# A change to a kernel

A Trainium2 kernel in Tile. Each change is traced through the code before it is run; then its result is given, and at the end why.

## The inputs

From the reference program:

~~~python
D_MODEL = 1024
BATCH = 1
SEQ = 1024
DEPTH = 2
HEAD_DIM = 64
A_HEADS = 4
A_QK_DIM = HEAD_DIM // 2
B_HEADS = 6
B_PATTERNS = ((128, 1), (512, 4), (2048, 16))
C_HEADS = 6
C_KV_HEADS = 2
C_HALF_WINDOW = 128
C_BLOCK = 128
Q_BLOCK = 128
N_ATTN_HEADS = A_HEADS + B_HEADS + C_HEADS
FFN_HIDDEN = -(-(8 * D_MODEL) // (3 * 256)) * 256
LN_EPS = 1e-5
NEG = -1e30
A_Q = A_HEADS * 2 * A_QK_DIM
A_K = A_HEADS * 2 * A_QK_DIM
A_V = A_HEADS * HEAD_DIM
B_Q = B_HEADS * HEAD_DIM
B_K = B_HEADS * HEAD_DIM
B_V = B_HEADS * HEAD_DIM
C_Q = C_HEADS * HEAD_DIM
C_K = C_KV_HEADS * HEAD_DIM
C_V = C_KV_HEADS * HEAD_DIM
IN_SPLITS = (A_Q, A_K, A_V, B_Q, B_K, B_V, C_Q, C_K, C_V)
IN_WIDTH = A_Q + A_K + A_V + B_Q + B_K + B_V + C_Q + C_K + C_V
VALUE_SLOTS = (2, 5, 8)
kernel_name = "hybrid_diff_dilated_swa_deepnorm_encoder"
_drawn_inputs = setup_inputs
def setup_inputs(seed: int = 0) -> dict:
    key = jax.random.key(seed)
    ks = jax.random.split(key, 13)
    beta = (8 * DEPTH) ** -0.25
    f32 = jnp.float32
    x = jax.random.normal(ks[0], (BATCH, SEQ, D_MODEL), f32)
    c = jax.random.normal(ks[1], (BATCH, D_MODEL), f32)
    w_ada = jax.random.normal(ks[2], (DEPTH, D_MODEL, 6 * D_MODEL), f32) * (0.1 * D_MODEL ** -0.5)
    b_ada = 0.02 * jax.random.normal(ks[3], (DEPTH, 6 * D_MODEL), f32)
    col_scale = np.ones((IN_WIDTH,), np.float32)
    off = 0
    for i, w in enumerate(IN_SPLITS):
        if i in VALUE_SLOTS:
            col_scale[off:off + w] = beta
        off += w
    w_in = jax.random.normal(ks[4], (DEPTH, D_MODEL, IN_WIDTH), f32) * (D_MODEL ** -0.5) * jnp.asarray(col_scale)
    lam = 0.1 * jax.random.normal(ks[5], (DEPTH, 4, A_QK_DIM), f32)
    subln_g = 1.0 + 0.02 * jax.random.normal(ks[6], (DEPTH, HEAD_DIM), f32)
    sink = 0.5 * jax.random.normal(ks[7], (DEPTH, C_HEADS), f32)
    w_out = jax.random.normal(ks[8], (DEPTH, D_MODEL, D_MODEL), f32) * (D_MODEL ** -0.5) * beta
    ln_g = 1.0 + 0.02 * jax.random.normal(ks[9], (DEPTH, 2, D_MODEL), f32)
    ln_b = 0.02 * jax.random.normal(ks[10], (DEPTH, 2, D_MODEL), f32)
    w_gu = jax.random.normal(ks[11], (DEPTH, D_MODEL, 2 * FFN_HIDDEN), f32) * (D_MODEL ** -0.5) * beta
    w_down = jax.random.normal(ks[12], (DEPTH, FFN_HIDDEN, D_MODEL), f32) * (FFN_HIDDEN ** -0.5) * beta
    return {"x": x, "c": c, "w_ada": w_ada, "b_ada": b_ada, "w_in": w_in, "lam": lam,
            "subln_g": subln_g, "sink": sink, "w_out": w_out, "ln_g": ln_g, "ln_b": ln_b,
            "w_gu": w_gu, "w_down": w_down}
def setup_inputs(seed=0):
    import zlib
    import numpy as np
    out = dict(_drawn_inputs(seed))
    spreads = {}
    factors = {'b_ada': 2.805, 'subln_g': 8.0, 'sink': 28.276}
    for name, (base, spread) in spreads.items():
        noise = np.random.default_rng([zlib.crc32(name.encode()), seed]).standard_normal(out[name].shape)
        drawn = base * np.exp(spread * noise) if base else spread * noise
        out[name] = __import__('jax').numpy.asarray(drawn.astype(out[name].dtype))
    for name, factor in factors.items():
        out[name] = (out[name] * factor).astype(out[name].dtype)
    return out
~~~

## The kernel

This version passes the check below. Parts that the changes do not touch are left out, as marked.

~~~python
import math
from contextlib import ExitStack
import numpy as np
import concourse.bass as bass
import concourse.tile as tile
from concourse import mybir
F32 = mybir.dt.float32
F32R = mybir.dt.float32r
F16 = mybir.dt.float16
BF16 = mybir.dt.bfloat16
I32 = mybir.dt.int32
AF = mybir.ActivationFunctionType
ALU = mybir.AluOpType
PSUM = bass.MemoryType.PSUM
DRAM = bass.MemoryType.DRAM
T = 1024
D = 1024
P = 128
NCH = 8
FH = 2816
NF = FH // P
DEPTH = 2
EPS = 1e-5
ALPHA = (2 * DEPTH) ** 0.25
BIG = 1e30
SLOPES = [float(np.float32(2.0 ** (-8.0 * i / 16))) for i in range(1, 17)]
SL_C = SLOPES[:6]
SL_A = SLOPES[6:10]
SL_B = SLOPES[10:]
C_ID, C_QS, C_BLK, C_D, C_DC = 0, 128, 136, 138, 138 + 1920
# ... lines 31 to 33 left out
C_ALL = C_I2 + 512
def const_table():
    p = np.arange(P)[:, None]
    t = np.zeros((P, C_ALL), np.float32)
    t[:, C_ID:C_ID + P] = np.eye(P)
# ... lines 39 to 41 left out
    for j in range(3):
        for r in range(2):
            t[64 * r:64 * r + 64, C_QS + 2 + j] = -(64 ** -0.5) / SL_B[2 * j + r]
            t[64 * r:64 * r + 64, C_QS + 5 + j] = -(64 ** -0.5) / SL_C[2 * j + r]
    t[:64, C_BLK] = 1.0 / 64
    t[64:, C_BLK + 1] = 1.0 / 64
    t[:, C_D:C_D + 1920] = np.abs(np.arange(1920)[None] - 896 - p)
    d = np.abs(p + 128 - np.arange(384)[None])
    t[:, C_DC:C_DC + 384] = np.where(d <= 128, d, BIG)
    d = np.abs(p + 64 - np.arange(256)[None])
    t[:, C_D1:C_D1 + 256] = np.where(d <= 64, d, BIG)
    for jt in range(2):
        d = np.abs(p + 128 * jt - np.arange(256)[None])
        n = (d <= 64).astype(int) + (d % 4 == 0)
        t[:, C_D23 + 256 * jt:C_D23 + 256 * jt + 256] = np.where(n > 0, 4.0 * d, BIG)
        t[:, C_I2 + 256 * jt:C_I2 + 256 * jt + 256] = n == 2
    return t
class Trunk:
    def __init__(self, ctx, tc, x, c, w_ada, b_ada, w_in, lam, subln_g, sink, w_out, ln_g, ln_b, w_gu, w_down, ct, out):
# ... lines 61 to 64 left out
        pool = lambda n, **k: ctx.enter_context(tc.tile_pool(name=n, bufs=1, **k))
        self.cp = pool("const")
        self.sb = pool("work")
        self.reg = None
        self.ps = pool("ps", space=PSUM)
        self.dr = pool("scratch", space=DRAM)
        self.n = 0
        self.pending = []
    BUFS = dict(H=16, O=16, X=8, E=3, raw=3, wh=2, wl=2, ST=4, BE=8, tab=1, V1=2, V2=2, bias=1, S=2, TA=2, MM=2)
    def t(self, tag, shape=(P, 1024), dt=F32):
        self.n += 1
        pool = self.ps if tag in ("S", "TA", "MM") else self.reg if tag in ("H", "BE", "tab", "V1", "V2", "bias") else self.sb
        return pool.tile(list(shape), dt, tag=tag, name=f"{tag}_{self.n}", bufs=self.BUFS[tag])
    def region(self):
        if self.reg is not None:
            self.reg.release()
        self.n += 1
        self.reg = self.tc.alloc_tile_pool(name=f"reg{self.n}", bufs=1, side="right", reuse_waits="tile")
    def small(self, shape, tag, bufs=2, dt=F32):
        self.n += 1
        return self.sb.tile(list(shape), dt, tag=tag, name=f"{tag}_{self.n}", bufs=bufs)
    def const(self, shape, name, dt=F32):
        return self.cp.tile(list(shape), dt, tag=name, name=name)
    def split(self, hi, lo, src):
        self.nc.scalar.copy(hi, src)
        self.nc.vector.tensor_tensor(out=lo, in0=src, in1=hi.bitcast(F32), op=ALU.subtract)
    def setup(self):
# ... lines 92 to 105 left out
        nc.sync.dma_start(crow, self.c.rearrange("o (k p) -> (o k) p", p=P))
        ps = self.t("MM", (P, 512))
        nc.tensor.transpose(ps[:, :NCH], crow, self.ident[:NCH, :NCH])
        self.csil = self.const([P, NCH], "csil")
        nc.scalar.activation(self.csil, ps[:, :NCH], AF.Silu)
        self.vec, self.der, self.lamneg, self.sinkb, self.subg = [], [], [], [], []
        for l in range(DEPTH):
            rows = self.t("E", (80, P))
            nc.sync.dma_start(rows[0:48], self.b_ada[l].rearrange("(j p) -> j p", p=P))
            nc.sync.dma_start(rows[48:64], self.ln_g[l].rearrange("i (k p) -> (i k) p", p=P))
            nc.sync.dma_start(rows[64:80], self.ln_b[l].rearrange("i (k p) -> (i k) p", p=P))
            ps = self.t("MM", (P, 512))
            nc.tensor.transpose(ps[:, :80], rows, self.ident[:80, :80])
            v = self.const([P, 80], f"vec{l}")
            nc.vector.tensor_copy(v, ps[:, :80])
            self.vec.append(v)
            self.der.append(self.const([P, 48], f"der{l}"))
            linit = 0.8 - 0.6 * math.exp(-0.3 * l)
            g0 = self.const([P, 1], f"subg{l}")
# ... lines 125 to 144 left out
            self.lamneg.append(ln)
    def mod_block(self, l, b, tag="ST"):
        nc = self.nc
        acc = self.t(tag, (P, 512))
        for k in range(NCH):
            raw = self.t(tag, (P, 512))
            nc.sync.dma_start(raw, self.w_ada[l, k * P:(k + 1) * P, b * 512:(b + 1) * 512])
            if k == 0:
                nc.vector.tensor_scalar(out=acc, in0=raw, scalar1=self.csil[:, 0:1], scalar2=None, op0=ALU.mult)
            else:
                nc.vector.scalar_tensor_tensor(out=acc, in0=raw, scalar=self.csil[:, k:k + 1], in1=acc, op0=ALU.mult, op1=ALU.add)
        self.pending.append((l, b, acc))
    def mod_finish(self):
        for a in self.pending:
            self.mod_columns(*a)
        self.pending = []
    def mod_columns(self, l, b, acc):
        nc = self.nc
        ps = self.t("MM", (P, 512))
# ... lines 164 to 173 left out
    def load_w(self, src, kt):
        nc = self.nc
        wh, wl = self.t("wh", dt=F32R), self.t("wl", dt=F32R)
        for k in range(0, kt, 4):
            n = min(4, kt - k)
            raw = self.t("raw", (P, 512))
            nc.sync.dma_start(raw[:, :n * P].rearrange("p (k m) -> p k m", m=P), src[k * P:(k + n) * P].rearrange("(k p) m -> p k m", p=P))
            with self.tc.high_priority():
                self.split(wh[:, k * P:(k + n) * P], wl[:, k * P:(k + n) * P], raw[:, :n * P])
        return [a[:, :kt * P].rearrange("p (k m) -> p k m", m=P) for a in (wh, wl)]
    def proj(self, ps, w, a, half):
        nc = self.nc
        wh, wl = w
        sl = slice(half * 512, half * 512 + 512)
        n = len(a)
        for k, (ah, al) in enumerate(a):
            nc.tensor.matmul(ps, wh[:, k], ah[:, sl], start=k == 0, stop=False)
            nc.tensor.matmul(ps, wh[:, k], al[:, sl], start=False, stop=False)
            nc.tensor.matmul(ps, wl[:, k], ah[:, sl], start=False, stop=k == n - 1)
    def rsqrt(self, v, w):
        nc = self.nc
        y = self.small([P, w], "rsy", 2)
        nc.vector.tensor_scalar(out=y.bitcast(I32), in0=v.bitcast(I32), scalar1=-0.5, scalar2=1597463007.0, op0=ALU.mult, op1=ALU.add)
        for _ in range(3):
            a = self.small([P, w], "rsa", 2)
            nc.vector.tensor_tensor(out=a, in0=y, in1=y, op=ALU.mult)
            nc.vector.scalar_tensor_tensor(out=a, in0=a, scalar=-0.5, in1=v, op0=ALU.mult, op1=ALU.mult)
            z = self.small([P, w], "rsy", 2)
            nc.vector.scalar_tensor_tensor(out=z, in0=a, scalar=1.5, in1=y, op0=ALU.add, op1=ALU.mult)
            y = z
        return y
    def modulate(self, X, H, l, b, half):
        nc = self.nc
        sl = slice(half * 512, half * 512 + 512)
        d = self.der[l]
        for k in range(NCH):
            h = self.t("ST", (P, 512))
            nc.gpsimd.tensor_scalar(out=h, in0=X[k][:, sl], scalar1=d[:, (b + 1) * 8 + k:(b + 1) * 8 + k + 1],
                                    scalar2=d[:, b * 8 + k:b * 8 + k + 1], op0=ALU.mult, op1=ALU.add)
            self.split(H[k][0][:, sl], H[k][1][:, sl], h)
    def add_sum(self, acc, X, d, half):
        sl = slice(half * 512, half * 512 + 512)
        if d == 1:
            acc.append(self.t("ST", (P, 512)))
            self.nc.gpsimd.tensor_tensor(out=acc[0], in0=X[0][:, sl], in1=X[1][:, sl], op=ALU.add)
        elif d > 1:
            self.nc.gpsimd.tensor_tensor(out=acc[0], in0=acc[0], in1=X[d][:, sl], op=ALU.add)
    def layer_norm(self, X, l, i, half, acc):
        nc = self.nc
        sl = slice(half * 512, half * 512 + 512)
        gv = self.vec[l][:, 48 + 8 * i:56 + 8 * i]
        bv = self.vec[l][:, 64 + 8 * i:72 + 8 * i]
        mean = self.t("S", (P, 512))
        nc.tensor.matmul(mean, self.mean1.to_broadcast([P, P]), acc[0], start=True, stop=True)
        sums = []
        for k in (0, 4, 1, 5, 2, 6, 3, 7):
            nc.vector.tensor_tensor(out=X[k][:, sl], in0=X[k][:, sl], in1=mean, op=ALU.subtract)
            sq = self.t("ST", (P, 512))
            nc.scalar.activation(sq, X[k][:, sl], AF.Square)
            if k % 4 == 0:
                sums.append(sq)
            else:
                g = k // 4
                (nc.vector if g else nc.gpsimd).tensor_tensor(out=sums[g], in0=sums[g], in1=sq, op=ALU.add)
        var = self.t("S", (P, 512))
        for b in range(4):
            for g in range(2):
                nc.tensor.matmul(var[:, b:b + 1], sums[g][:, b * P:(b + 1) * P], self.mean1[:, 0:1], start=g == 0, stop=g == 1)
        v = self.small([P, 4], "var")
        nc.vector.tensor_scalar(out=v, in0=var[:, :4], scalar1=EPS / ALPHA ** 2, scalar2=None, op0=ALU.add)
        r = self.rsqrt(v, 4)
        rb = self.t("S", (P, 512))
        for b in range(4):
            nc.tensor.matmul(rb[:, b * P:(b + 1) * P], r[:, b:b + 1].to_broadcast([P, P]), self.ident, start=True, stop=True)
        for k in range(NCH):
            xs = X[k][:, sl]
            nc.vector.scalar_tensor_tensor(out=xs, in0=xs, scalar=gv[:, k:k + 1], in1=rb, op0=ALU.mult, op1=ALU.mult)
            nc.scalar.activation(xs, xs, AF.Identity, bias=bv[:, k:k + 1])
    def group_a(self, l, H, outs):
# ... lines 253 to 261 left out
        keep = self.dr.tile([4, 2, P, T], F32, name=f"ka{self.n}", tag=f"ka{self.n}")
        VT = [[self.t("O", dt=F32R).rearrange("p (b h c) -> p b h c", b=4, h=2) for _ in range(2)] for _ in range(2)]
        for half in range(2):
# ... lines 265 to 292 left out
        for j in range(2):
            V = VT[j]
            stacks = []
            for m in range(4):
                Q, K = self.t("X", dt=F32R), self.t("X", dt=F32R)
# ... lines 298 to 303 left out
            for r in range(2):
                a = 2 * j + r
                m_a = SL_A[a]
                for g in range(4):
                    pt = [[self.t("O", dt=F32R).rearrange("p (k q) -> p k q", q=256) for _ in range(2)] for _ in range(2)]
                    for qi in range(2):
# ... lines 310 to 312 left out
                        for m in range(2):
                            Q, K = stacks[2 * r + m]
                            S = self.t("S")
# ... lines 316 to 349 left out
            for half in range(2):
# ... lines 351 to 367 left out
                self.split(oh[:, sl], ol[:, sl], raw[:, sl])
    def project_bc(self, l, H, kqk, kv):
        nc = self.nc
        for j in (9, 12, 13, 0, 3, 6, 10, 1, 4, 7, 11, 2, 5, 8):
            yield
            wt = self.load_w(self.w_in[l][:, 768 + j * P:768 + (j + 1) * P], NCH)
            q = self.qs[:, 2 + j:3 + j] if j < 3 else self.qs[:, j - 4:j - 3] if 9 <= j < 12 else None
            for half in range(2):
                sl = slice(half * 512, half * 512 + 512)
                ps = self.t("MM", (P, 512))
                self.proj(ps, wt, H, half)
                if 6 <= j < 9 or j == 13:
                    jv = 3 if j == 13 else j - 6
                    vt, vs = self.t("ST", (P, 512)), self.t("ST", (P, 512))
                    nc.scalar.copy(vt, ps)
                    ps = self.t("MM", (P, 512))
                    for b in range(4):
                        nc.tensor.transpose(ps[:, b * P:(b + 1) * P], vt[:, b * P:(b + 1) * P], self.ident)
                    nc.scalar.copy(vs, ps)
                    nc.sync.dma_start(kv[jv, sl].rearrange("(b p) f -> p b f", p=P), vs.rearrange("p (b f) -> p b f", f=P))
                    continue
                jq = j if j < 6 else j - 3
                hi, lo = self.t("ST", (P, 512), F32R), self.t("ST", (P, 512), F32R)
                if q is not None:
                    nc.scalar.mul(hi, ps, q)
                    nc.vector.scalar_tensor_tensor(out=lo, in0=ps, scalar=q, in1=hi.bitcast(F32), op0=ALU.mult, op1=ALU.subtract)
                else:
                    self.split(hi, lo, ps)
                nc.sync.dma_start(kqk[jq, 0, :, sl], hi.bitcast(F32))
                nc.sync.dma_start(kqk[jq, 1, :, sl], lo.bitcast(F32))
    def fetch(self, src, tag="X"):
        t = self.t(tag)
        self.nc.sync.dma_start(t, src)
        return t
    def stack_q(self, src, r, tag):
        out = []
        for u in range(2):
            t = self.t(tag, dt=F32R)
            self.nc.sync.dma_start(t.bitcast(F32), src[u, 64 * r:64 * r + 64].rearrange("(o p) t -> o p t", o=1).to_broadcast([2, 64, T]))
            out.append(t)
        return out
    def stack_k(self, src, r, tag):
        t = self.t(tag, dt=F32R)
        self.nc.sync.dma_start(t.bitcast(F32), src[:, 64 * r:64 * r + 64])
        return t
    def scores(self, out, Q, K):
        self.nc.tensor.matmul(out, Q[0], K, start=True, stop=False)
        self.nc.tensor.matmul(out, Q[1], K, start=False, stop=True)
    def transpose_pv(self, av, e, blocks, r, flip, opened=False, last=False):
        nc = self.nc
        ps = self.t("TA", (P, 512))
        pt = self.t("ST", (P, 512))
        for b, (v, c0, c1) in enumerate(blocks):
            nc.tensor.transpose(ps[:c1 - c0, b * P:b * P + P], e[:, c0:c1], self.ident)
        cp = nc.scalar.copy if flip else nc.vector.tensor_copy
        if all(c1 - c0 == P for _, c0, c1 in blocks):
            cp(pt[:, :len(blocks) * P], ps[:, :len(blocks) * P])
        else:
            for b, (v, c0, c1) in enumerate(blocks):
                cp(pt[:c1 - c0, b * P:b * P + P], ps[:c1 - c0, b * P:b * P + P])
        for b, (v, c0, c1) in enumerate(blocks):
            kk = slice(0, c1 - c0)
            nc.tensor.matmul(av, v[kk], pt[kk, b * P:b * P + P], start=b == 0 and not opened,
                             stop=b == len(blocks) - 1 and (last or not opened))
    def groups_bc(self, l, kqk, kv):
        nc = self.nc
        tab = self.t("tab", (P, 1664))
        nc.sync.dma_start(tab, self.ct[:, C_DC:C_DC + 1664])
        self.dc, self.d1, self.d23, self.i2 = tab[:, 0:384], tab[:, 384:640], tab[:, 640:1152], tab[:, 1152:1664]
        vc = self.fetch(kv[3].rearrange("(b p) f -> p b f", p=P)).rearrange("p (b f) -> p b f", f=P)
        kc, V = {}, {}
        O = [(self.t("O", dt=F32R), self.t("O", dt=F32R)) for _ in range(6)]
        S = {}
        for h in range(8):
            if h >= 2:
                self.b_values(l, h - 2, V[(h - 2) // 2], O[(h - 2) // 2], *S[h - 2])
            if h < 6:
                if h % 2 == 0:
                    V[h // 2] = self.b_load(kv[h // 2])
                S[h] = self.b_scores(l, h, kqk)
                if l == 0:
                    self.mod_finish()
                    self.mod_block(0, 4 + h, "raw")
                    if h == 5:
                        self.mod_finish()
                        self.mod_block(0, 10, "raw")
            if 1 <= h < 7:
                self.c_head(l, h - 1, kqk, kc, vc, O[3 + (h - 1) // 2])
        if l == 0:
            self.mod_finish()
            self.mod_block(0, 11, "raw")
            self.mod_finish()
        return O
    def c_head(self, l, h, kqk, kc, vc, O):
        nc = self.nc
        j, r, kv, m_h = h // 2, h % 2, h // 3, SL_C[h]
        fr = slice(64 * r, 64 * r + 64)
        if kv not in kc:
            kc[kv] = self.stack_k(kqk[9], kv, "X")
        Q = self.stack_q(kqk[6 + j], r, "E")
        mn, ls = self.small([P, 8], "Cmn"), self.small([P, 8], "Cls")
        sk, rc = self.small([P, 8], "Csk"), self.small([P, 8], "Crc")
        nsk = self.small([P, 1], "Cns")
        nc.vector.tensor_scalar(out=nsk, in0=self.sinkb[l][:, h:h + 1], scalar1=-1.0, scalar2=None, op0=ALU.mult)
        for half in range(2):
            av = self.t("MM", (P, 512))
            es = []
            for i2 in (2 * half, 2 * half + 1):
                S = self.t("S").rearrange("p (u k) -> p u k", u=2)
                e = self.t(("wh", "wl")[i2 % 2], (P, 2, 384))
                es.append(e)
                for u in range(2):
                    i = i2 * 2 + u
                    k0, k1 = max(0, i - 1) * P, min(8, i + 2) * P
                    c0 = k0 - (i - 1) * P
                    cs = slice(c0, c0 + k1 - k0)
                    self.scores(S[:, u, cs], [q[:, i * P:(i + 1) * P] for q in Q], kc[kv][:, k0:k1])
                    nc.vector.tensor_tensor_reduce(out=e[:, u, cs], in0=S[:, u, cs], in1=self.dc[:, cs], op0=ALU.add, op1=ALU.min,
                                                   scale=m_h, scalar=nsk, accum_out=mn[:, i:i + 1])
                    nc.scalar.activation(e[:, u, cs], e[:, u, cs], AF.Exp, bias=mn[:, i:i + 1], scale=-1.0, accum_out=ls[:, i:i + 1])
            ii = slice(4 * half, 4 * half + 4)
            nc.scalar.activation(sk[:, ii], mn[:, ii], AF.Exp, bias=self.sinkb[l][:, h:h + 1])
            nc.vector.tensor_tensor(out=sk[:, ii], in0=sk[:, ii], in1=ls[:, ii], op=ALU.add)
            nc.vector.reciprocal(rc[:, ii], sk[:, ii])
            for i in range(4 * half, 4 * half + 4):
                e = es[i // 2 - 2 * half][:, i % 2]
                bl = [b for b in range(3) if 0 <= i - 1 + b < 8]
                cs = slice(bl[0] * P, bl[-1] * P + P)
                nc.gpsimd.tensor_scalar(out=e[:, cs], in0=e[:, cs], scalar1=rc[:, i:i + 1], scalar2=1.0, op0=ALU.mult, op1=ALU.mult)
                self.transpose_pv(av[fr, (i % 4) * P:(i % 4 + 1) * P], e,
                                  [(vc[:, i - 1 + b, 64 * kv:64 * kv + 64], b * P, b * P + P) for b in bl], r, i % 2)
            sl = slice(half * 512, half * 512 + 512)
            self.split(O[0][fr, sl], O[1][fr, sl], av[fr])
    def b_load(self, kv):
        nc = self.nc
        V1 = self.t("V1", (P, 9, P))
        nc.sync.dma_start(V1[0:64, 0], kv[0:64])
        nc.sync.dma_start(V1[:, 1:8], kv[64:960].rearrange("(b p) f -> p b f", p=P))
        nc.sync.dma_start(V1[0:64, 8], kv[960:1024])
        V2 = self.t("V2", (P, 2, 4, P))
        for jt in range(2):
            nc.sync.dma_start(V2[:, jt], kv[512 * jt:512 * jt + 512].rearrange("(p c) f -> p c f", c=4))
        return V1, V2
    def b_scores(self, l, h, kqk):
        nc = self.nc
        j, r, m_h = h // 2, h % 2, SL_B[h]
        own = self.small([P, 2, 8, 2], "Bst", 3)
        Q = self.stack_q(kqk[j], r, "X")
        K = self.stack_k(kqk[3 + j], r, "X")
        qc = [q.rearrange("f (j p c) -> f c j p", j=2, c=4) for q in Q]
        kcl = K.rearrange("f (j c) -> f c j", c=4)
        bias = self.t("bias", (P, 512))
        nc.vector.scalar_tensor_tensor(out=bias, in0=self.i2, scalar=-math.log(2.0) / m_h, in1=self.d23, op0=ALU.mult, op1=ALU.add)
        E1, E2 = [], []
        for g in range(2):
            S = self.t("S").rearrange("p (u k) -> p u k", u=4)
            e = self.t("BE").rearrange("p (u k) -> p u k", u=4)
            E1.append(e)
            for u in range(4):
                i = 4 * g + u
                k0, k1 = max(0, i * P - 64), min(T, i * P + 192)
                cs = slice(k0 - i * P + 64, k1 - i * P + 64)
                self.scores(S[:, u, cs], [q[:, i * P:(i + 1) * P] for q in Q], K[:, k0:k1])
                nc.vector.tensor_tensor_reduce(out=e[:, u, cs], in0=S[:, u, cs], in1=self.d1[:, cs], op0=ALU.add, op1=ALU.min,
                                               scale=m_h, scalar=BIG, accum_out=own[:, 0, i, 0:1])
                nc.scalar.activation(e[:, u, cs], e[:, u, cs], AF.Exp, bias=own[:, 0, i, 0:1], scale=-1.0, accum_out=own[:, 0, i, 1:2])
        for jt in range(2):
            S = self.t("S").rearrange("p (u k) -> p u k", u=4)
            e = self.t("BE").rearrange("p (u k) -> p u k", u=4)
            E2.append(e)
            for c in range(4):
                u = 4 * jt + c
                self.scores(S[:, c], [q[:, c, jt] for q in qc], kcl[:, c])
                nc.vector.tensor_tensor_reduce(out=e[:, c], in0=S[:, c], in1=bias[:, jt * 256:jt * 256 + 256], op0=ALU.add, op1=ALU.min,
                                               scale=m_h, scalar=BIG, accum_out=own[:, 1, u, 0:1])
                nc.scalar.activation(e[:, c], e[:, c], AF.Exp, bias=own[:, 1, u, 0:1], scale=-1.0, accum_out=own[:, 1, u, 1:2])
        oth = self.small([P, 2, 8, 2], "Bso", 3)
        ex = self.dr.tile([2, T, 2], F32, name=f"bx{l}{h}", tag=f"bx{l}{h}")
        nat = lambda s: ex[s].rearrange("(i p) s -> p i s", p=P)
        cls = lambda s, jt: ex[s, 512 * jt:512 * jt + 512].rearrange("(p c) s -> p c s", c=4)
        nc.sync.dma_start(nat(0), own[:, 0])
        for jt in range(2):
            nc.sync.dma_start(cls(1, jt), own[:, 1, 4 * jt:4 * jt + 4])
        nc.sync.dma_start(oth[:, 0], nat(1))
        for jt in range(2):
            nc.sync.dma_start(oth[:, 1, 4 * jt:4 * jt + 4], cls(0, jt))
        return E1, E2, own, oth
    def b_values(self, l, h, V, O, E1, E2, own, oth):
        nc = self.nc
        V1, V2 = V
        r = h % 2
        fr = slice(64 * r, 64 * r + 64)
        a, b = own, oth
        M = self.small([P, 2, 8], "BM", 1)
        nc.vector.tensor_tensor(out=M, in0=a[:, :, :, 0], in1=b[:, :, :, 0], op=ALU.min)
        w = self.small([P, 2, 2, 8], "Bw", 1)
        nc.vector.tensor_tensor(out=w[:, 0], in0=M, in1=a[:, :, :, 0], op=ALU.subtract)
        nc.vector.tensor_tensor(out=w[:, 1], in0=M, in1=b[:, :, :, 0], op=ALU.subtract)
        nc.scalar.activation(w, w, AF.Exp)
        t1, t2 = self.small([P, 2, 8], "Bt1", 1), self.small([P, 2, 8], "Bt2", 1)
        nc.vector.tensor_tensor(out=t1, in0=w[:, 0], in1=a[:, :, :, 1], op=ALU.mult)
        nc.vector.tensor_tensor(out=t2, in0=w[:, 1], in1=b[:, :, :, 1], op=ALU.mult)
        nc.vector.tensor_tensor(out=t1, in0=t1, in1=t2, op=ALU.add)
        nc.vector.reciprocal(t2, t1)
        fac = self.small([P, 2, 8], "Bf")
        nc.vector.tensor_tensor(out=fac, in0=t2, in1=w[:, 0], op=ALU.mult)
        for half in range(2):
            sl = slice(half * 512, half * 512 + 512)
            av = self.t("MM", (P, 512))
            nc.tensor.matmul(av[fr], self.zero, self.zero[:, 0:1].to_broadcast([1, 512]), start=True, stop=False)
            cls = av[fr].rearrange("f (p c) -> f c p", c=4)
            for lay in (0, 1):
                for q in range(4):
                    i = 4 * half + q
                    e = (E2 if lay else E1)[half][:, q]
                    c0, c1 = (0, 256) if lay else (64 if i == 0 else 0, 192 if i == 7 else 256)
                    nc.gpsimd.tensor_scalar(out=e[:, c0:c1], in0=e[:, c0:c1], scalar1=fac[:, lay, i:i + 1], scalar2=1.0, op0=ALU.mult, op1=ALU.mult)
                    vs = [V2[:, 0, q, fr], V2[:, 1, q, fr]] if lay else [V1[:, i, fr], V1[:, i + 1, fr]]
                    self.transpose_pv(cls[:, q] if lay else av[fr, q * P:(q + 1) * P], e, [(vs[0], c0, 128), (vs[1], 128, c1)], r, q % 2, True, lay == 1 and q == 3)
            self.split(O[0][fr, sl], O[1][fr, sl], av[fr])
    def residual(self, X, l, b, d, half, ps):
        sl = slice(half * 512, half * 512 + 512)
        self.nc.vector.scalar_tensor_tensor(out=X[d][:, sl], in0=ps, scalar=self.der[l][:, b * 8 + d:b * 8 + d + 1], in1=X[d][:, sl], op0=ALU.mult, op1=ALU.add)
    def new_h(self):
        return [(self.t("H", dt=F32R), self.t("H", dt=F32R)) for _ in range(NCH)]
    def gate(self, l, f, H, halves, sg, hid):
        nc = self.nc
        wg = self.load_w(self.w_gu[l][:, f * P:(f + 1) * P], NCH)
        for half in halves:
            ps = self.t("MM", (P, 512))
            self.proj(ps, wg, H, half)
            nc.scalar.activation(sg[:, half * 512:half * 512 + 512], ps, AF.Silu)
        wu = self.load_w(self.w_gu[l][:, FH + f * P:FH + (f + 1) * P], NCH)
        for half in halves:
            sl = slice(half * 512, half * 512 + 512)
            ps = self.t("TA", (P, 512))
            self.proj(ps, wu, H, half)
            nc.vector.tensor_tensor(out=sg[:, sl], in0=ps, in1=sg[:, sl], op=ALU.mult)
            self.split(hid[0][:, sl], hid[1][:, sl], sg[:, sl])
    def down(self, l, fs, hid, X, halves, acc=None):
        for d in range(NCH):
            wd = self.load_w(self.w_down[l][fs[0] * P:(fs[-1] + 1) * P, d * P:(d + 1) * P], len(fs))
            for half in halves:
                S = self.t("S", (P, 512))
                self.proj(S, wd, hid, half)
                self.residual(X, l, 5, d, half, S)
                if acc is not None:
                    self.add_sum(acc, X, d, half)
    GROUPS = ((0, 4), (4, 8), (8, 11), (11, 14), (14, 18), (18, 22))
    def ffn(self, l, X, H, norm):
        groups = [list(range(a, b)) for a, b in self.GROUPS]
        new = lambda: (self.t("O", dt=F32R), self.t("O", dt=F32R))
        for n, fs in enumerate(groups):
            last = n == len(groups) - 1
            hid = [new() for _ in fs]
            if n == 0 or last:
                for half in range(2):
                    for f, h in zip(fs, hid):
                        self.gate(l, f, H, (half,), self.t("E"), h)
                    if last:
                        if half:
                            norm[1]()
                        acc = []
                        self.down(l, fs, hid, X, (half,), acc)
                        norm[0](half, acc)
                if not last:
                    self.down(l, fs, hid, X, (0, 1))
            else:
                for f, h in zip(fs, hid):
                    self.gate(l, f, H, (0, 1), self.t("E"), h)
                self.mod_finish()
                self.down(l, fs, hid, X, (0, 1))
            if l + 1 < DEPTH and n < 4:
                for b in range(3 * n, min(12, 3 * n + 3)):
                    self.mod_block(l + 1, b)
    def output(self, X, half):
        nc = self.nc
        for i in range(4 * half, 4 * half + 4):
            o = self.t("O")
            for kh in range(2):
                ps = self.t("TA", (P, 512))
                for b in range(4):
                    k = kh * 4 + b
                    nc.tensor.transpose(ps[:, b * P:(b + 1) * P], X[k][:, i * P:(i + 1) * P], self.ident)
                (nc.scalar.copy if kh else nc.vector.tensor_copy)(o[:, kh * 512:kh * 512 + 512], ps)
            nc.sync.dma_start(self.out[0, i * P:(i + 1) * P, :], o)
    def run(self):
        nc = self.nc
        self.setup()
        X = [self.t("X") for _ in range(NCH)]
        for i in range(NCH):
            st = self.t("O")
            nc.sync.dma_start(st, self.x[0, i * P:(i + 1) * P, :])
            for kh in range(2):
                ps = self.t("TA", (P, 512))
                for b in range(4):
                    k = kh * 4 + b
                    nc.tensor.transpose(ps[:, b * P:(b + 1) * P], st[:, k * P:(k + 1) * P], self.ident)
                for b in range(4):
                    k = kh * 4 + b
                    (nc.scalar.copy if b % 2 else nc.vector.tensor_copy)(X[k][:, i * P:(i + 1) * P], ps[:, b * P:(b + 1) * P])
        for b in (2, 3, 0, 1):
            self.mod_block(0, b)
            self.mod_finish()
        self.region()
        H = self.new_h()
        for half in range(2):
            self.modulate(X, H, 0, 0, half)
        for l in range(DEPTH):
            xk = self.dr.tile([NCH, P, T], F32, name=f"xk{l}", tag=f"xk{l}")
            for k in range(NCH):
                nc.sync.dma_start(xk[k], X[k])
            O = []
            kqk = self.dr.tile([10, 2, P, T], F32, name=f"kqk{l}", tag=f"kqk{l}")
            kv = self.dr.tile([4, T, P], F32, name=f"kv{l}", tag=f"kv{l}")
            ga, gb = self.group_a(l, H, O), self.project_bc(l, H, kqk, kv)
            for u, _ in enumerate(ga):
                if u % 7 in (0, 2, 4):
                    next(gb, None)
            for _ in gb:
                pass
            self.region()
            O += self.groups_bc(l, kqk, kv)
            X = [self.fetch(xk[k], "X") for k in range(NCH)]
            self.region()
            H = self.new_h()
            for half in range(2):
                acc = []
                for d in range(NCH):
                    wt = self.load_w(self.w_out[l][:, d * P:(d + 1) * P], NCH)
                    ps = self.t("MM", (P, 512))
                    self.proj(ps, wt, O, half)
                    self.residual(X, l, 2, d, half, ps)
                    self.add_sum(acc, X, d, half)
                self.layer_norm(X, l, 0, half, acc)
                self.modulate(X, H, l, 3, half)
            last = l + 1 == DEPTH
            nxt = []
            def norm_half(half, acc):
                self.layer_norm(X, l, 1, half, acc)
                if last:
                    self.output(X, half)
                elif half:
                    self.modulate(X, nxt, l + 1, 0, half)
            def switch():
                if not last:
                    self.region()
                    nxt.extend(self.new_h())
                    self.modulate(X, nxt, l + 1, 0, 0)
            self.ffn(l, X, H, (norm_half, switch))
            H = nxt
        self.reg.release()
def trunk(tc, *args):
    with ExitStack() as ctx:
        Trunk(ctx, tc, *args).run()
_INS = ["x", "c", "w_ada", "b_ada", "w_in", "lam", "subln_g", "sink", "w_out", "ln_g", "ln_b", "w_gu", "w_down"]
def kernel(**inputs):
    import concourse.bacc as _bacc
    from concourse.bass_utils import run_bass_kernel_spmd as _run
    nc = _bacc.Bacc("TRN2", target_bir_lowering=False, num_devices=1)
    arrays, args = {}, []
    for name in _INS:
        a = np.ascontiguousarray(inputs[name])
        arrays[f"in_{name}"] = a
        args.append(nc.dram_tensor(f"in_{name}", a.shape, mybir.dt.from_np(a.dtype), kind="ExternalInput").ap())
    ct = const_table()
    arrays["in_ct"] = ct
    args.append(nc.dram_tensor("in_ct", ct.shape, F32, kind="ExternalInput").ap())
    args.append(nc.dram_tensor("out_0", (1, T, D), F32, kind="ExternalOutput").ap())
    with tile.TileContext(nc) as tc:
        trunk(tc, *args)
    r = _run(nc, [arrays], core_ids=[0])
    return r.results[0]["out_0"]
~~~

## The check

Each version is built for the chip and then run in the instruction-level simulator with its race detector on. The run must end, and the outputs must be finite and agree with the reference within bounds. A version can fail by a data race, a semaphore race, a deadlock, NaN or inf, wrong values, a read of memory that it has not written, or a refusal by the build. The simulator fills memory that was never written with NaN and refuses most reads of bytes that still belong to an earlier tile. Tile gives a tile its slot at its first write; tiles of one tag take their slots in the order in which the code first writes them, while other ready work may be reordered; a deadlock over slots is found when the kernel is built.

## Change 1, to the kernel above

~~~diff
--- before.py
+++ after.py
@@ -65,21 +65,29 @@
         pool = lambda n, **k: ctx.enter_context(tc.tile_pool(name=n, bufs=1, **k))
         self.cp = pool("const")
         self.sb = pool("work")
-        self.reg = None
+        self.reg = self.psr = None
         self.ps = pool("ps", space=PSUM)
         self.dr = pool("scratch", space=DRAM)
         self.n = 0
         self.pending = []
-    BUFS = dict(H=16, O=16, X=8, E=3, raw=3, wh=2, wl=2, ST=4, BE=8, tab=1, V1=2, V2=2, bias=1, S=2, TA=2, MM=2)
+    BUFS = dict(H=16, O=16, X=8, E=3, raw=3, wh=2, wl=2, ST=4, BE=8, tab=1, V1=2, V2=2, bias=1, TA=2, MM=2)
     def t(self, tag, shape=(P, 1024), dt=F32):
         self.n += 1
-        pool = self.ps if tag in ("S", "TA", "MM") else self.reg if tag in ("H", "BE", "tab", "V1", "V2", "bias") else self.sb
+        if tag in ("S", "AV"):
+            return self.psr.tile(list(shape), dt, tag=tag, name=f"{tag}_{self.n}", bufs=self.banks[tag])
+        pool = self.ps if tag in ("TA", "MM") else self.reg if tag in ("H", "BE", "tab", "V1", "V2", "bias") else self.sb
         return pool.tile(list(shape), dt, tag=tag, name=f"{tag}_{self.n}", bufs=self.BUFS[tag])
     def region(self):
         if self.reg is not None:
             self.reg.release()
         self.n += 1
         self.reg = self.tc.alloc_tile_pool(name=f"reg{self.n}", bufs=1, side="right", reuse_waits="tile")
+    def psum(self, **banks):
+        if self.psr is not None:
+            self.psr.release()
+        self.n += 1
+        self.banks = banks
+        self.psr = self.tc.alloc_tile_pool(name=f"psr{self.n}", bufs=1, space=PSUM, reuse_waits="tile")
     def small(self, shape, tag, bufs=2, dt=F32):
         self.n += 1
         return self.sb.tile(list(shape), dt, tag=tag, name=f"{tag}_{self.n}", bufs=bufs)
@@ -435,69 +443,97 @@
         nc.sync.dma_start(tab, self.ct[:, C_DC:C_DC + 1664])
         self.dc, self.d1, self.d23, self.i2 = tab[:, 0:384], tab[:, 384:640], tab[:, 640:1152], tab[:, 1152:1664]
         vc = self.fetch(kv[3].rearrange("(b p) f -> p b f", p=P)).rearrange("p (b f) -> p b f", f=P)
-        kc, V = {}, {}
-        O = [(self.t("O", dt=F32R), self.t("O", dt=F32R)) for _ in range(6)]
-        S = {}
-        for h in range(8):
-            if h >= 2:
-                self.b_values(l, h - 2, V[(h - 2) // 2], O[(h - 2) // 2], *S[h - 2])
-            if h < 6:
+        kc, V, O, st = {}, {}, {}, {}
+        def pair(j):
+            if j not in O:
+                O[j] = (self.t("O", dt=F32R), self.t("O", dt=F32R))
+            return O[j]
+        def scores():
+            for h in range(6):
                 if h % 2 == 0:
                     V[h // 2] = self.b_load(kv[h // 2])
-                S[h] = self.b_scores(l, h, kqk)
-                if l == 0:
-                    self.mod_finish()
-                    self.mod_block(0, 4 + h, "raw")
-                    if h == 5:
-                        self.mod_finish()
-                        self.mod_block(0, 10, "raw")
-            if 1 <= h < 7:
-                self.c_head(l, h - 1, kqk, kc, vc, O[3 + (h - 1) // 2])
-        if l == 0:
-            self.mod_finish()
-            self.mod_block(0, 11, "raw")
-            self.mod_finish()
-        return O
-    def c_head(self, l, h, kqk, kc, vc, O):
-        nc = self.nc
-        j, r, kv, m_h = h // 2, h % 2, h // 3, SL_C[h]
-        fr = slice(64 * r, 64 * r + 64)
+                yield from self.b_scores(l, h, kqk, st)
+        def values():
+            for h in range(6):
+                yield from self.b_values(l, h, V[h // 2], pair(h // 2), *st.pop(h))
+        def chead():
+            prev = None
+            for h in range(6):
+                for half in range(2):
+                    if half == 0:
+                        c = self.c_setup(l, h, kqk, kc)
+                    cur = self.c_values(l, h, c, half, vc, pair(3 + h // 2))
+                    for i in range(4 * half, 4 * half + 4):
+                        self.c_scores(h, c, i, kc)
+                        if prev is not None:
+                            next(prev)
+                        yield
+                    prev = cur
+            for _ in prev:
+                yield
+        bs, bv, ch = scores(), values(), chead()
+        live = True
+        n = 0
+        while live:
+            live = False
+            for start, g in ((self.LAG, bv), (0, bs), (self.CLAG, ch)):
+                if n < start:
+                    live = True
+                elif next(g, self) is not self:
+                    live = True
+            if l == 0 and n in (8, 16, 24):
+                self.mod_finish()
+                if n < 24:
+                    self.mod_block(0, 3 + n // 8, "raw")
+            n += 1
+        return [O[j] for j in range(6)]
+    LAG, CLAG = 12, 4
+    def c_setup(self, l, h, kqk, kc):
+        nc = self.nc
+        j, r, kv = h // 2, h % 2, h // 3
         if kv not in kc:
             kc[kv] = self.stack_k(kqk[9], kv, "X")
         Q = self.stack_q(kqk[6 + j], r, "E")
-        mn, ls = self.small([P, 8], "Cmn"), self.small([P, 8], "Cls")
-        sk, rc = self.small([P, 8], "Csk"), self.small([P, 8], "Crc")
         nsk = self.small([P, 1], "Cns")
         nc.vector.tensor_scalar(out=nsk, in0=self.sinkb[l][:, h:h + 1], scalar1=-1.0, scalar2=None, op0=ALU.mult)
-        for half in range(2):
-            av = self.t("MM", (P, 512))
-            es = []
-            for i2 in (2 * half, 2 * half + 1):
-                S = self.t("S").rearrange("p (u k) -> p u k", u=2)
-                e = self.t(("wh", "wl")[i2 % 2], (P, 2, 384))
-                es.append(e)
-                for u in range(2):
-                    i = i2 * 2 + u
-                    k0, k1 = max(0, i - 1) * P, min(8, i + 2) * P
-                    c0 = k0 - (i - 1) * P
-                    cs = slice(c0, c0 + k1 - k0)
-                    self.scores(S[:, u, cs], [q[:, i * P:(i + 1) * P] for q in Q], kc[kv][:, k0:k1])
-                    nc.vector.tensor_tensor_reduce(out=e[:, u, cs], in0=S[:, u, cs], in1=self.dc[:, cs], op0=ALU.add, op1=ALU.min,
-                                                   scale=m_h, scalar=nsk, accum_out=mn[:, i:i + 1])
-                    nc.scalar.activation(e[:, u, cs], e[:, u, cs], AF.Exp, bias=mn[:, i:i + 1], scale=-1.0, accum_out=ls[:, i:i + 1])
-            ii = slice(4 * half, 4 * half + 4)
-            nc.scalar.activation(sk[:, ii], mn[:, ii], AF.Exp, bias=self.sinkb[l][:, h:h + 1])
-            nc.vector.tensor_tensor(out=sk[:, ii], in0=sk[:, ii], in1=ls[:, ii], op=ALU.add)
-            nc.vector.reciprocal(rc[:, ii], sk[:, ii])
-            for i in range(4 * half, 4 * half + 4):
-                e = es[i // 2 - 2 * half][:, i % 2]
-                bl = [b for b in range(3) if 0 <= i - 1 + b < 8]
-                cs = slice(bl[0] * P, bl[-1] * P + P)
-                nc.gpsimd.tensor_scalar(out=e[:, cs], in0=e[:, cs], scalar1=rc[:, i:i + 1], scalar2=1.0, op0=ALU.mult, op1=ALU.mult)
-                self.transpose_pv(av[fr, (i % 4) * P:(i % 4 + 1) * P], e,
-                                  [(vc[:, i - 1 + b, 64 * kv:64 * kv + 64], b * P, b * P + P) for b in bl], r, i % 2)
-            sl = slice(half * 512, half * 512 + 512)
-            self.split(O[0][fr, sl], O[1][fr, sl], av[fr])
+        return dict(Q=Q, nsk=nsk, mn=self.small([P, 8], "Cmn"), ls=self.small([P, 8], "Cls"), e={})
+    def c_scores(self, h, c, i, kc):
+        nc = self.nc
+        u = i % 2
+        if u == 0:
+            c["t"] = self.t(("wh", "wl")[i // 2 % 2], (P, 2, 384))
+        e = c["e"][i] = c["t"][:, u]
+        S = self.t("S", (P, 512))
+        k0, k1 = max(0, i - 1) * P, min(8, i + 2) * P
+        c0 = k0 - (i - 1) * P
+        cs = slice(c0, c0 + k1 - k0)
+        mn, ls = c["mn"], c["ls"]
+        self.scores(S[:, cs], [q[:, i * P:(i + 1) * P] for q in c["Q"]], kc[h // 3][:, k0:k1])
+        nc.vector.tensor_tensor_reduce(out=e[:, cs], in0=S[:, cs], in1=self.dc[:, cs], op0=ALU.add, op1=ALU.min,
+                                       scale=SL_C[h], scalar=c["nsk"], accum_out=mn[:, i:i + 1])
+        nc.scalar.activation(e[:, cs], e[:, cs], AF.Exp, bias=mn[:, i:i + 1], scale=-1.0, accum_out=ls[:, i:i + 1])
+    def c_values(self, l, h, c, half, vc, O):
+        nc = self.nc
+        r, kv = h % 2, h // 3
+        fr = slice(64 * r, 64 * r + 64)
+        mn, ls = c["mn"], c["ls"]
+        sk, rc = self.small([P, 4], "Csk"), self.small([P, 4], "Crc")
+        ii = slice(4 * half, 4 * half + 4)
+        nc.scalar.activation(sk, mn[:, ii], AF.Exp, bias=self.sinkb[l][:, h:h + 1])
+        nc.vector.tensor_tensor(out=sk, in0=sk, in1=ls[:, ii], op=ALU.add)
+        nc.vector.reciprocal(rc, sk)
+        av = self.t("AV", (P, 512))
+        for n, i in enumerate(range(4 * half, 4 * half + 4)):
+            e = c["e"].pop(i)
+            bl = [b for b in range(3) if 0 <= i - 1 + b < 8]
+            cs = slice(bl[0] * P, bl[-1] * P + P)
+            nc.gpsimd.tensor_scalar(out=e[:, cs], in0=e[:, cs], scalar1=rc[:, n:n + 1], scalar2=1.0, op0=ALU.mult, op1=ALU.mult)
+            self.transpose_pv(av[fr, n * P:(n + 1) * P], e,
+                              [(vc[:, i - 1 + b, 64 * kv:64 * kv + 64], b * P, b * P + P) for b in bl], r, i % 2)
+            if n == 3:
+                sl = slice(half * 512, half * 512 + 512)
+                self.split(O[0][fr, sl], O[1][fr, sl], av[fr])
+            yield
     def b_load(self, kv):
         nc = self.nc
         V1 = self.t("V1", (P, 9, P))
@@ -508,7 +544,7 @@
         for jt in range(2):
             nc.sync.dma_start(V2[:, jt], kv[512 * jt:512 * jt + 512].rearrange("(p c) f -> p c f", c=4))
         return V1, V2
-    def b_scores(self, l, h, kqk):
+    def b_scores(self, l, h, kqk, st):
         nc = self.nc
         j, r, m_h = h // 2, h % 2, SL_B[h]
         own = self.small([P, 2, 8, 2], "Bst", 3)
@@ -518,29 +554,29 @@
         kcl = K.rearrange("f (j c) -> f c j", c=4)
         bias = self.t("bias", (P, 512))
         nc.vector.scalar_tensor_tensor(out=bias, in0=self.i2, scalar=-math.log(2.0) / m_h, in1=self.d23, op0=ALU.mult, op1=ALU.add)
-        E1, E2 = [], []
-        for g in range(2):
-            S = self.t("S").rearrange("p (u k) -> p u k", u=4)
-            e = self.t("BE").rearrange("p (u k) -> p u k", u=4)
-            E1.append(e)
-            for u in range(4):
-                i = 4 * g + u
-                k0, k1 = max(0, i * P - 64), min(T, i * P + 192)
-                cs = slice(k0 - i * P + 64, k1 - i * P + 64)
-                self.scores(S[:, u, cs], [q[:, i * P:(i + 1) * P] for q in Q], K[:, k0:k1])
-                nc.vector.tensor_tensor_reduce(out=e[:, u, cs], in0=S[:, u, cs], in1=self.d1[:, cs], op0=ALU.add, op1=ALU.min,
-                                               scale=m_h, scalar=BIG, accum_out=own[:, 0, i, 0:1])
-                nc.scalar.activation(e[:, u, cs], e[:, u, cs], AF.Exp, bias=own[:, 0, i, 0:1], scale=-1.0, accum_out=own[:, 0, i, 1:2])
-        for jt in range(2):
-            S = self.t("S").rearrange("p (u k) -> p u k", u=4)
-            e = self.t("BE").rearrange("p (u k) -> p u k", u=4)
-            E2.append(e)
-            for c in range(4):
-                u = 4 * jt + c
-                self.scores(S[:, c], [q[:, c, jt] for q in qc], kcl[:, c])
-                nc.vector.tensor_tensor_reduce(out=e[:, c], in0=S[:, c], in1=bias[:, jt * 256:jt * 256 + 256], op0=ALU.add, op1=ALU.min,
-                                               scale=m_h, scalar=BIG, accum_out=own[:, 1, u, 0:1])
-                nc.scalar.activation(e[:, c], e[:, c], AF.Exp, bias=own[:, 1, u, 0:1], scale=-1.0, accum_out=own[:, 1, u, 1:2])
+        E = [[None, None], [None, None]]
+        for half in range(2):
+            for lay in range(2):
+                e = E[lay][half] = self.t("BE").rearrange("p (u k) -> p u k", u=4)
+                for q2 in range(2):
+                    S = self.t("S", (P, 512)).rearrange("p (u k) -> p u k", u=2)
+                    for u in range(2):
+                        q = 2 * q2 + u
+                        i = 4 * half + q
+                        if lay == 0:
+                            k0, k1 = max(0, i * P - 64), min(T, i * P + 192)
+                            cs = slice(k0 - i * P + 64, k1 - i * P + 64)
+                            self.scores(S[:, u, cs], [t[:, i * P:(i + 1) * P] for t in Q], K[:, k0:k1])
+                            bb = self.d1[:, cs]
+                        else:
+                            cs = slice(0, 256)
+                            self.scores(S[:, u], [t[:, q, half] for t in qc], kcl[:, q])
+                            bb = bias[:, half * 256:half * 256 + 256]
+                        nc.vector.tensor_tensor_reduce(out=e[:, q, cs], in0=S[:, u, cs], in1=bb, op0=ALU.add, op1=ALU.min,
+                                                       scale=m_h, scalar=BIG, accum_out=own[:, lay, i, 0:1])
+                        nc.scalar.activation(e[:, q, cs], e[:, q, cs], AF.Exp, bias=own[:, lay, i, 0:1], scale=-1.0, accum_out=own[:, lay, i, 1:2])
+                    if half + lay + q2 < 3:
+                        yield
         oth = self.small([P, 2, 8, 2], "Bso", 3)
         ex = self.dr.tile([2, T, 2], F32, name=f"bx{l}{h}", tag=f"bx{l}{h}")
         nat = lambda s: ex[s].rearrange("(i p) s -> p i s", p=P)
@@ -551,8 +587,9 @@
         nc.sync.dma_start(oth[:, 0], nat(1))
         for jt in range(2):
             nc.sync.dma_start(oth[:, 1, 4 * jt:4 * jt + 4], cls(0, jt))
-        return E1, E2, own, oth
-    def b_values(self, l, h, V, O, E1, E2, own, oth):
+        st[h] = (E, own, oth)
+        yield
+    def b_values(self, l, h, V, O, E, own, oth):
         nc = self.nc
         V1, V2 = V
         r = h % 2
@@ -576,15 +613,19 @@
             av = self.t("MM", (P, 512))
             nc.tensor.matmul(av[fr], self.zero, self.zero[:, 0:1].to_broadcast([1, 512]), start=True, stop=False)
             cls = av[fr].rearrange("f (p c) -> f c p", c=4)
-            for lay in (0, 1):
+            for lay in range(2):
                 for q in range(4):
                     i = 4 * half + q
-                    e = (E2 if lay else E1)[half][:, q]
+                    e = E[lay][half][:, q]
                     c0, c1 = (0, 256) if lay else (64 if i == 0 else 0, 192 if i == 7 else 256)
                     nc.gpsimd.tensor_scalar(out=e[:, c0:c1], in0=e[:, c0:c1], scalar1=fac[:, lay, i:i + 1], scalar2=1.0, op0=ALU.mult, op1=ALU.mult)
                     vs = [V2[:, 0, q, fr], V2[:, 1, q, fr]] if lay else [V1[:, i, fr], V1[:, i + 1, fr]]
-                    self.transpose_pv(cls[:, q] if lay else av[fr, q * P:(q + 1) * P], e, [(vs[0], c0, 128), (vs[1], 128, c1)], r, q % 2, True, lay == 1 and q == 3)
-            self.split(O[0][fr, sl], O[1][fr, sl], av[fr])
+                    end = lay == 1 and q == 3
+                    self.transpose_pv(cls[:, q] if lay else av[fr, q * P:(q + 1) * P], e, [(vs[0], c0, 128), (vs[1], 128, c1)], r, q % 2, True, end)
+                    if end:
+                        self.split(O[0][fr, sl], O[1][fr, sl], av[fr])
+                    if q % 2:
+                        yield
     def residual(self, X, l, b, d, half, ps):
         sl = slice(half * 512, half * 512 + 512)
         self.nc.vector.scalar_tensor_tensor(out=X[d][:, sl], in0=ps, scalar=self.der[l][:, b * 8 + d:b * 8 + d + 1], in1=X[d][:, sl], op0=ALU.mult, op1=ALU.add)
@@ -624,6 +665,9 @@
                 for half in range(2):
                     for f, h in zip(fs, hid):
                         self.gate(l, f, H, (half,), self.t("E"), h)
+                    if l == 0 and n == 0:
+                        self.mod_block(0, 10 + half, "raw")
+                        self.mod_finish()
                     if last:
                         if half:
                             norm[1]()
@@ -680,6 +724,7 @@
             O = []
             kqk = self.dr.tile([10, 2, P, T], F32, name=f"kqk{l}", tag=f"kqk{l}")
             kv = self.dr.tile([4, T, P], F32, name=f"kv{l}", tag=f"kv{l}")
+            self.psum(S=2)
             ga, gb = self.group_a(l, H, O), self.project_bc(l, H, kqk, kv)
             for u, _ in enumerate(ga):
                 if u % 7 in (0, 2, 4):
@@ -687,7 +732,9 @@
             for _ in gb:
                 pass
             self.region()
+            self.psum(S=3, AV=1)
             O += self.groups_bc(l, kqk, kv)
+            self.psum(S=4)
             X = [self.fetch(xk[k], "X") for k in range(NCH)]
             self.region()
             H = self.new_h()
@@ -695,6 +742,10 @@
                 acc = []
                 for d in range(NCH):
                     wt = self.load_w(self.w_out[l][:, d * P:(d + 1) * P], NCH)
+                    if l == 0 and half == 0 and d % 2 == 0:
+                        self.mod_block(0, 6 + d // 2, "raw")
+                        if d == 6:
+                            self.mod_finish()
                     ps = self.t("MM", (P, 512))
                     self.proj(ps, wt, O, half)
                     self.residual(X, l, 2, d, half, ps)
@@ -717,6 +768,7 @@
             self.ffn(l, X, H, (norm_half, switch))
             H = nxt
         self.reg.release()
+        self.psr.release()
 def trunk(tc, *args):
     with ExitStack() as ctx:
         Trunk(ctx, tc, *args).run()
~~~

### Trace

1. The hunks in order.
   - `__init__`, `BUFS`, `t`, `psum`: tag `S` leaves the fixed PSUM pool. `S` and `AV` come from a replaceable pool `psr`, with counts in `self.banks`.
   - `groups_bc`: three generators (`scores`, `values`, `chead`) interleaved with `LAG`=12 and `CLAG`=4. Ada blocks 4 and 5 run at n = 8 and 16, and a last finish at n = 24.
   - `c_head` becomes `c_setup`, `c_scores`, `c_values`, touching `E`, `wh`, `wl`, `Cmn`, `Cls`, `Csk`, `Crc`, `AV`.
   - `b_scores` and `b_values`: one-bank `S` tiles, order (half, lay), yields.
   - `ffn`: blocks 10 and 11 in group 0 of layer 0, tag `raw`.
   - `run`: `psum(S=2)`, `psum(S=3, AV=1)`, `psum(S=4)`, blocks 6 to 9 inside the `w_out` loop, a final release.

2. PSUM banks. `ps` holds TA 2 + MM 2 = 4 banks. In `group_a`, `self.t("S")` is (P,1024) fp32, 4096 B, two banks, so S=2 takes 4: total 8. In `groups_bc` each `S` is (P,512), so 3 + 1 = 4: total 8. In `w_out` and the FFN, S=4 gives 4: total 8. The Trainium skill's PSUM page gives eight 2 KiB banks per partition, so every phase fits. Whether the left-out part of `setup` asks for `S` while `psr` is None cannot be seen.

3. Do the `values` steps ever run ahead of their data? `b_scores` yields 8 times per head (seven under `half + lay + q2 < 3`, then one after `st[h] = (E, own, oth)`). Head h sets `st[h]` at n = 8h+7. `b_values` yields 4 per half, 8 per head, so head h pops at n = 12+8h. Head 0: 7 before 12. Head 3: 31 before 36. Head 5: 47 before 52. Each key exists when popped.

4. `BE`, 8 slots. Tiles are first written at even units of `b_scores`; a tile is finished at odd units of `b_values`. At n = 12 there are 7 written and 0 finished. At n = 14, 8 written and 1 finished (n = 13). At n = 16, 9 written, 2 finished. At n = 18, 10 and 3. The maximum is 7 live, so `BE=8` holds.

5. `V1`/`V2`, 2 slots: loads at n = 0, 16, 32. Heads 0 and 1 read `V[0]` for n = 12..27, which ends before 32. `Bst`/`Bso` have 3 slots: `own` is written from 8h and last read at 12+8h, at most 2 live. `bias` has one slot and is rewritten at 8h+8, after unit 7.

6. `chead`. `cur` is a lazy generator; its four parts run in the four `next(prev)` calls of the following half. `c["e"].pop(i)` finds entries 0..3 or 4..7 written one half earlier. The tile for i = 0,1 is `wh`, 2,3 `wl`, 4,5 `wh`, 6,7 `wl`. Per tag the previous half and the current half are live: 2 against 2. The third `wh` tile is written after the first has been consumed. `Q` of head h is last used at i = 7, before the next `c_setup` fills `E`. `Cmn` and `Cls` live one head plus the next half, 2 slots. The last part at n == 3 runs `split` before its yield, and `for _ in prev` drains head 5. `AV` has one occupant at a time.

7. `O` and `X`. `pair(j)` makes 12 tiles beside the pairs from `group_a`, and the list order 0..5 matches `w_out`'s chunk order. `X` holds `vc`, up to two `kc` and three of one B head: 6 of 8.

8. `MM`, 2 slots: `av` of `b_values` spans yields, and `mod_finish` at n = 16 or 24 adds one `ps` at a time. Two live, which fits in the printed lines; part of `mod_columns` is left out.

9. Are the ada columns ready in time? Blocks 4,5 feed columns 16..23 (`residual(X, l, 2, ...)`): finished at n = 24, before `w_out`. Blocks 6..9 feed columns 24..39 (`modulate(X, H, l, 3, half)`): finished at d == 6 of half 0. Blocks 10,11 feed `residual(..., 5, ...)` in `down`: both are finished inside the `for half` loop of n == 0. The order of values is sound.

10. Now the slots of tag `raw` in the `w_out` loop. `BUFS` has `raw=3`. `mod_block(..., "raw")` draws both `acc = self.t(tag, ...)` and each `raw = self.t(tag, ...)` from it, and `self.pending.append((l, b, acc))` keeps `acc` alive until `mod_finish`. The new code finishes only `if d == 6`. Hand run at l = 0, half = 0:
    - d = 0: `load_w` uses its raws and frees them. Block 6: raw k=0, acc6, raw k=1 and so on. Afterwards acc6 is live (1 slot).
    - d = 2: block 7: acc6, raw k=0, acc7 fill 3 slots; raw k=1 reuses raw k=0's slot. Afterwards acc6 and acc7 are live.
    - d = 3 and the load of d = 4: one free slot, each raw in turn; this proceeds.
    - d = 4: block 8: raw k=0 takes the third slot. The `tensor_scalar(out=acc, in0=raw, ...)` is acc8's first write and needs a slot. The occupants are acc6, acc7 and raw k=0, and raw k=0 is released only after this same instruction has read it.

11. Could acc6 or acc7 be released early by reordering? Their readers are in `mod_columns`, traced at d = 6, and begin with an `MM` tile. Tiles of `MM` are first written in code order, so that tile follows the `ps` of proj d = 5. That projection needs the weights of d = 5, whose `load_w` raws come after acc8 in tag `raw`. So acc8 waits for acc6's release, which waits for proj d = 5, which waits for raws behind acc8. The cycle is closed on every schedule. Before the change each `"raw"` block was preceded by `mod_finish`, so only one acc was held.

12. The `ffn` addition is different: block 10 is finished at once, then block 11, so one acc is held and three slots suffice. Blocks 4 and 5 in `groups_bc` also hold one each.

13. Weighing. The bank totals, the generator lags and the column order all close. The `raw` tag needs a fourth slot at d = 4 of the first `w_out` pass and has three, whatever the engines do. The forecast is a slot deadlock, found while the kernel is being built, before any value is computed.

Verdict before the run: it deadlocks (chance of passing: 3 in 100).

### Result

The version deadlocked.

~~~text
DeadlockException: Deadlock detected!
Tile Cns_3329_16305 (needed by I-16306, InstTensorScalarPtr from kernel.py::498) is waiting for a slot of tag 'Cns' of pool 'work' (bufs=2); all of that tag's slots are held by Cns_3171_15681, Cns_3231_15909.
Tile raw_1473_6367 (needed by I-6370, InstTensorScalarPtr from kernel.py::161) is waiting for a slot of tag 'raw' of pool 'work' (bufs=3); all of that tag's slots are held by raw_1434_6169, raw_1454_6268, raw_1474_6368.
If the tiles on a line above must be live at the same time, raise bufs= for their tag or give some of them another tag.
  line 789, in kernel: with tile.TileContext(nc) as tc:
~~~

## Trying a fix

Step 10 found this fault: raw_1473_6367 is acc8, I-6370 its first write, and the holders are acc6 (raw_1434_6169), acc7 (raw_1454_6268) and raw k=0 (raw_1474_6368). The Cns line is a consequence: its later numbers belong to layer 1, whose early readers sit behind this cycle.

~~~diff
--- before.py
+++ after.py
@@ -745,6 +745,5 @@
                     if l == 0 and half == 0 and d % 2 == 0:
                         self.mod_block(0, 6 + d // 2, "raw")
-                        if d == 6:
-                            self.mod_finish()
+                        self.mod_finish()
                     ps = self.t("MM", (P, 512))
                     self.proj(ps, wt, O, half)
~~~

Each block's columns are now traced before the next block, so one acc is held and three raw slots suffice, as for blocks 10 and 11. Blocks 6 to 9 still finish before modulate. MM gains three separate short uses, each between projections. The left-out lines of mod_columns are likely safe one block at a time. The remaining risk is a hidden fault in layer 1 or in the replaceable PSUM pool. Chance of passing: 82 in 100.

The patched version passed the check.

The pass confirms that finishing each block breaks the `raw` cycle, and the `Cns` line went with it, with no edit to that tag; the patched version was not run on a chip. The patch cures the fault and gives up the batch of four finishes at d = 6. Finishing at d = 2 and d = 6 is another place by slot count, not run. "MM gains three separate short uses" is false as a count: `mod_columns` runs once per pending block, four times either way, and the patch only moves three of those runs to d = 0, 2 and 4.

## Why change 1 failed

The rule that decides the case is in the stated check: tiles of one tag are first written in code order, so when every slot of a tag is held and the next tile needs one, at least one holder must be releasable without that tile and without any tile that comes after it in the tag. A holder may wait for later tiles of its own tag as long as those tiles can still get slots, as each accumulator waits for the `raw` tiles of its own block. Before the change each block of tag `raw` was preceded by `mod_finish`, which kept one accumulator pending at most.

On a chip. The build stops while the instructions are being ordered, so no program exists and nothing reaches a chip.

The trace in hindsight. Steps 10 and 11 decided it and hold: the first counts the slots at d = 4, the second closes the cycle through the projection of d = 5. The `Cns` line was not foreseen as a symptom. Step 2 leaves `setup` open and step 8 leaves `mod_columns` open; the patched version, which keeps both, settles those two for the check, along with the generator lags of steps 3 to 7. No second fault showed.

To carry over. When deferred work is moved or its finishing call made rarer, count per tag the results still pending plus the tiles each new call needs at once, and compare the sum with the tag's slots. Where the sum is larger, check whether the call that frees a slot stands behind the tile that lacks one or behind later tiles of the same tag.
